# A change to a kernel

A Trainium2 kernel in raw Bass. Each change is traced through the code before it is run; then its result is given, and at the end why.

## The inputs

From the reference program:

~~~python
D_MODEL = 2048
BATCH = 1
SEQ = 256
DEPTH = 1
DEC_BATCH = 8
DEC_SEQ = 16
PAST_LEN = 128
CHUNK = 64
N_META = 16
D_CONV = D_MODEL // 2
CONV_W = 3
D_SSM = D_MODEL // 2
SSM_H = 16
SSM_G = D_SSM // SSM_H
SSM_P = 64
N_EGROUPS = 4
EXPERTS_PER_GROUP = 8
N_EXPERTS = N_EGROUPS * EXPERTS_PER_GROUP
TOP_K_IN_GROUP = 2
D_EXPERT = D_MODEL // 8
EPS = 1e-6
D_IN = 3 * D_CONV + D_SSM + 2 * D_MODEL
DT_MIN = 1e-3
DT_MAX = 1e-1
kernel_name = "gated_conv_s5_hmoe_stream_step"
_drawn_inputs = setup_inputs
def setup_inputs(seed: int = 0) -> dict:
    key = jax.random.key(seed)
    ks = jax.random.split(key, 32)
    f32 = jnp.float32
    nrm = lambda k, shape, scale: jax.random.normal(k, shape, f32) * scale
    n_idx = jnp.arange(SSM_P, dtype=f32)
    log_dt = jax.random.uniform(ks[9], (DEPTH, SSM_G), f32, math.log(DT_MIN), math.log(DT_MAX))
    return {
        "x_prompt": nrm(ks[0], (BATCH, SEQ, D_MODEL), 1.0),
        "x_sample": nrm(ks[1], (DEC_BATCH, DEC_SEQ, D_MODEL), 1.0),
        "state_conv": nrm(ks[2], (DEPTH, DEC_BATCH, CONV_W - 1, D_CONV), 1.0),
        "state_ssm_re": nrm(ks[3], (DEPTH, DEC_BATCH, SSM_G, SSM_P), 0.1),
        "state_ssm_im": nrm(ks[4], (DEPTH, DEC_BATCH, SSM_G, SSM_P), 0.1),
        "meta_tokens": nrm(ks[5], (N_META, D_MODEL), 1.0),
        "norm1": 1.0 + nrm(ks[6], (DEPTH, D_MODEL), 0.02),
        "w_in": nrm(ks[7], (DEPTH, D_MODEL, D_IN), D_MODEL ** -0.5),
        "conv_w": nrm(ks[8], (DEPTH, CONV_W, D_CONV), CONV_W ** -0.5),
        "lam_re": -0.5 + nrm(ks[10], (DEPTH, SSM_G, SSM_P), 0.01),
        "lam_im": math.pi * n_idx + nrm(ks[11], (DEPTH, SSM_G, SSM_P), 0.01),
        "log_dt": log_dt,
        "ssm_b_re": nrm(ks[12], (DEPTH, SSM_G, SSM_P, SSM_H), (2 * SSM_H) ** -0.5),
        "ssm_b_im": nrm(ks[13], (DEPTH, SSM_G, SSM_P, SSM_H), (2 * SSM_H) ** -0.5),
        "ssm_c_re": nrm(ks[14], (DEPTH, SSM_G, SSM_H, SSM_P), (2 * SSM_P) ** -0.5),
        "ssm_c_im": nrm(ks[15], (DEPTH, SSM_G, SSM_H, SSM_P), (2 * SSM_P) ** -0.5),
        "ssm_d": nrm(ks[16], (DEPTH, D_SSM), 1.0),
        "w_glu": nrm(ks[17], (DEPTH, D_SSM, D_SSM), D_SSM ** -0.5),
        "w_conv_out": nrm(ks[18], (DEPTH, D_CONV, D_MODEL), D_CONV ** -0.5),
        "w_ssm_out": nrm(ks[19], (DEPTH, D_SSM, D_MODEL), D_SSM ** -0.5),
        "w_o": nrm(ks[20], (DEPTH, D_MODEL, D_MODEL), D_MODEL ** -0.5),
        "norm2": 1.0 + nrm(ks[21], (DEPTH, D_MODEL), 0.02),
        "w_coarse": nrm(ks[22], (DEPTH, D_MODEL, N_EGROUPS), D_MODEL ** -0.5),
        "w_fine": nrm(ks[23], (DEPTH, D_MODEL, N_EXPERTS), D_MODEL ** -0.5),
        "w_gate": nrm(ks[24], (DEPTH, N_EXPERTS, D_MODEL, D_EXPERT), D_MODEL ** -0.5),
        "w_up": nrm(ks[25], (DEPTH, N_EXPERTS, D_MODEL, D_EXPERT), D_MODEL ** -0.5),
        "w_down": nrm(ks[26], (DEPTH, N_EXPERTS, D_EXPERT, D_MODEL), D_EXPERT ** -0.5),
        "final_norm": 1.0 + nrm(ks[27], (D_MODEL,), 0.02),
    }
def setup_inputs(seed=0):
    import zlib
    import numpy as np
    out = dict(_drawn_inputs(seed))
    spreads = {}
    factors = {}
    for name, (base, spread) in spreads.items():
        noise = np.random.default_rng([zlib.crc32(name.encode()), seed]).standard_normal(out[name].shape)
        drawn = base * np.exp(spread * noise) if base else spread * noise
        out[name] = __import__('jax').numpy.asarray(drawn.astype(out[name].dtype))
    for name, factor in factors.items():
        out[name] = (out[name] * factor).astype(out[name].dtype)
    return out
~~~

## The kernel

This version passes the check below. Parts that the changes do not touch are left out, as marked.

~~~python
from contextlib import ExitStack
import concourse.bass as bass
# ... lines 3 to 8 stand in the diff
ACT = mybir.ActivationFunctionType
AX = mybir.AxisListType
P = 128
L = 16
UW = 256
# ... lines 14 to 20 stand in the diff
PI = 3.141592653589793
PI_SAFE = 3.1415925
FAR = 1 << 20
def build(nc, ins, outs):
    (x_prompt, x_sample, state_conv, state_re, state_im, meta, norm1, w_in, conv_w, lam_re, lam_im, log_dt,
     b_re, b_im, c_re, c_im, ssm_d, w_glu, w_co, w_so, w_o, norm2, w_coarse, w_fine, w_gate, w_up, w_down,
     final_norm) = ins
    (y_prompt, y_sample, nconv_p, nre_p, nim_p, nconv_s, nre_s, nim_s) = outs
    D = w_in.shape[1]
    DH = w_glu.shape[1]
# ... lines 31 to 33 left out
    T = NCH * L
    KD, KH = D // P, DH // P
    NG, NP_, NH = b_re.shape[1], b_re.shape[2], b_re.shape[3]
    NST = NG * NP_ // P
    SPF = NST // KH
    NE = w_gate.shape[1]
    NEG = w_coarse.shape[2]
    EPG = NE // NEG
    NR = NEG + NE
    DE = w_gate.shape[3]
    Q = 4
    TQ = T // Q
    JQ = L // Q
    MORE = -(-T // C)
    NITEM = MORE * NE
# ... lines 49 to 52 left out
    with ctx:
        def sb(name, shape, dt=F32):
            return ctx.enter_context(nc.sbuf_tensor(name, shape, dt))
        def sem(name):
            return ctx.enter_context(nc.semaphore(name))
# ... lines 58 to 61 left out
        tab = dram("tab", (C * NITEM, 2), U32)
# ... lines 63 to 81 left out
        stat = sb("stat", [P, 8, Q])
        base = (nc.sbuf_base + 31) // 32 * 32
        end = nc.sbuf_usable_end
        def at(name, off, shape, dt=F32):
            n = 4
            for s in shape[1:]:
                n *= s
            assert base + off + n <= end, (name, base + off + n, end)
            return nc.alloc_sbuf_tensor_at(name, shape, dt, offset=base + off)
        UNIT = UK * UW
        UB = UNIT * 4
        TB = T * 4
# ... lines 94 to 141 left out
        a_h = a_t + Q * D * 4
        htok = at("htok", a_t, [P, Q, D])
        xt2 = at("xt2", a_h, [P, Q, D])
        assert a_h >= a_xs and a_h + Q * D * 4 <= a_bc + 2 * KH * P * 4
        a_w = a_h + Q * D * 4
        hT = at("hT", a_w, [P, 2, 2, T])
        g2b = at("g2b", a_w + 4 * TB, [P, D])
        a_k = a_w + 4 * TB + D * 4
        SQ1 = D * 3 // 4
        mjunk = at("mjunk", a_m, [P, SQ1])
        mraw_a = at("mraw_a", 6 * 2 * UB, [P, MRAW // 2, UNIT])
        mraw_b = at("mraw_b", a_h, [P, MRAW // 2, UNIT])
        mraw = [t[:, x, :] for t in (mraw_a, mraw_b) for x in range(MRAW // 2)]
        M_ORDER = (1, 2, 0, 3, 4, 5)
# ... lines 156 to 171 stand in the diff
        wk = at("wk", a_k + 1024, [P, 2, Q])
        flag = at("flag", a_k + 1024 + 64, [P, 1], I32)
        wr = at("wr", a_k + 1152, [P, KD, NR])
        xst = at("xst", a_k + 1152 + KD * NR * 4, [P, Q, UW])
        rt = lambda name, off, shape, dt=F32: at(name, a_spl + SPL * UB + off, shape, dt)
        lg = rt("lg", 0, [P, Q, NR])
        cpad = rt("cpad", 1024, [P, Q, 8])
        m8 = rt("m8", 1280, [P, Q, 8])
        i8 = rt("i8", 1536, [P, Q, 8], U32)
        lmask = rt("lmask", 1792, [P, Q, EPG, NEG])
        lfg = rt("lfg", 2816, [P, Q, EPG])
        v8 = rt("v8", 3072, [P, Q, 8])
        j8 = rt("j8", 3328, [P, Q, 8], U32)
# ... lines 185 to 216 stand in the diff
        idn = sem("idn")
        far_in = sem("far_in")
        tab_ok = sem("tab_ok")
# ... lines 220 to 222 left out
        a_in_ = sem("a_in_")
# ... lines 224 to 226 left out
        ptr = sem("ptr")
        ptr_read = sem("ptr_read")
# ... lines 229 to 237 stand in the diff
        loc = sem("loc")
        loc_done = sem("loc_done")
# ... lines 240 to 243 left out
        yw = sem("yw")
        gel_done = sem("gel_done")
# ... lines 246 to 253 stand in the diff
        hrow = [sem("hrow0"), sem("hrow1")]
        res_done, xst_done, wr_done, mg_done = sem("res_done"), sem("xst_done"), sem("wr_done"), sem("mg_done")
        ldx_done, bb_done, ctz, zl_done, f_sq = (sem("ldx_done"), sem("bb_done"), sem("ctz"), sem("zl_done"),
# ... lines 257 to 263 stand in the diff
        g_done = sem("g_done")
        v_done, v_out = sem("v_done"), sem("v_out")
        r_exp, r_arg = sem("r_exp"), sem("r_arg")
# ... lines 267 to 275 stand in the diff
        ix_done = sem("ix_done")
        xg_in = sem("xg_in")
        xg_tr = sem("xg_tr")
        xh_done, xl_done = sem("xh_done"), sem("xl_done")
        silu_done, am_done, a_tr, ah_done, al_done = (sem("silu_done"), sem("am_done"), sem("a_tr"),
                                                      sem("ah_done"), sem("al_done"))
        yo_done, yo_out = sem("yo_done"), sem("yo_out")
# ... lines 283 to 289 stand in the diff
        def ge(eng, s, v):
            if not (isinstance(v, int) and v <= 0):
                eng.wait_ge(s, v)
        class Own:
            def __init__(self, eng, s, start=0):
                self.eng, self.s, self.n, self.base = eng, s, 0, start
            def __call__(self, ins):
                ins.then_inc(self.s, 1)
                self.n += 1
                self.eng.wait_ge(self.s, self.base + self.n)
# ... lines 300 to 314 left out
        NH2, ND2 = KH // 2, KD // 2
# ... lines 316 to 334 left out
        def bcast(v, n):
            return v.rearrange("(a d) -> a d", a=1).to_broadcast([P, n])
# ... lines 337 to 341 left out
        def _(sp):
# ... lines 343 to 390 left out
            def mload(n, src, k):
                s = cursor[0] % MRAW
                cursor[0] += 1
                if isinstance(n, int) and n == 2:
                    sp.wait_ge(htr, ND2)
                    sp.wait_ge(h_ss, 2 * Q)
                if isinstance(n, int) and n == 3:
                    for q in range(Q):
                        sp.wait_ge(v_done, q + 1)
                        sp.dma_start(vbuf[q * TQ:(q + 1) * TQ, :], xt2[0:TQ, q, :]).then_inc(v_out, 16)
                    sp.wait_ge(v_out, 16 * Q)
# ... lines 402 to 422 left out
            load_d(6 * NE - 2, NE - 1)
            sp.wait_ge(yo_out, 16 * NE)
# ... lines 425 to 430 stand in the diff
                        n = e + (ps - 1) * NE
                        sp.wait_ge(o_ye, n + 1)
                        sp.dma_start(ogu[:, 0], w_gate_v[e]).then_inc(o_w, 16)
                        sp.dma_start(ogu[:, 1], w_up_v[e]).then_inc(o_w, 16)
# ... lines 435 to 441 stand in the diff
                for j in range(q * JQ, (q + 1) * JQ):
# ... lines 443 to 453 stand in the diff
        def _(act):
            for r0, src in ((0, norm1[0].rearrange("(k p) -> k p", p=P)),
# ... lines 456 to 464 left out
            def hi(n):
# ... lines 466 to 469 left out
                act.activation(spH[:, s, :], raw[:, s, :], ACT.Copy).then_inc(hi_done, 1)
# ... lines 471 to 476 left out
            def bu_prepare(ft, par):
                ge(act, bu_done, 8 * (ft - 1))
                act.activation(btc[:, par], BT[:, ft], ACT.Copy).then_inc(cpy_done, 1)
                act.activation(usc[:, par], xs[:, ft], ACT.Copy).then_inc(cpy_done, 1)
                ge(act, y_done, ft - 1)
                for half in range(2):
                    p0, c0 = 64 * half, NH * half
                    act.activation(ctc[p0:p0 + 64, par].rearrange("p c (s h) -> p c s h", h=32)[:, :, :, c0:c0 + NH],
                                   CT[p0:p0 + 64, ft], ACT.Copy).then_inc(cpy_done, 1)
            def bu_read_(ft, par):
                for s in range(SPF):
                    for c in range(2):
                        act.wait_ge(bu_done, ft * 8 + 2 * s + c + 1)
                        act.activation(st[:, par, :, c, s, :],
                                       PS[:, B_BU + (2 * s + c) % 3, 0:T].rearrange("p (j h) -> p j h", h=NCH),
                                       ACT.Copy).then_inc(bu_read, 1)
# ... lines 493 to 498 left out
            for q in range(Q):
# ... lines 500 to 502 left out
                act.activation(sq[0:TQ, :], xt[0:TQ, q, :], ACT.Square,
                               accum_out=stat[0:TQ, 0, q:q + 1]).then_inc(ss_done, 1)
# ... lines 505 to 599 left out
            act.dma_start(g2b[:, :], bcast(norm2[0], D)).then_inc(g2_in, 16)
            act.wait_ge(out_in, 16 * 10)
            act.wait_ge(xt2_in, 16 * 3 * L)
            def squares(x, c0, c1):
                for q in range(Q):
                    ge(act, h_ss, Q * x // 4 + q)
                    act.activation(mjunk[0:TQ, 0:c1 - c0], htok[0:TQ, q, c0:c1], ACT.Square,
                                   accum_out=stat[0:TQ, x, q:q + 1]).then_inc(h_ss, 1)
            def w_o_group(i, h, tail):
# ... lines 609 to 612 left out
                act.activation(xst[0:TQ], xt2[0:TQ, :, bass.ds(g * UW, UW)], ACT.Copy).then_inc(xst_done, 1)
# ... lines 614 to 618 left out
                act.activation(hT[:, h], PS[:, 2 * h:2 * h + 2, 0:T], ACT.Copy).then_inc(hT_done, 1)
# ... lines 620 to 630 left out
            act.wait_ge(h_rs, 1)
            act.activation(stat[0:TQ, 2, :], stat[0:TQ, 1, :], ACT.Sqrt).then_inc(a_in_, 1)
            act.wait_ge(rn_done, 1)
            act.wait_ge(g_done, ND2)
# ... lines 635 to 637 left out
            act.wait_ge(r_arg, 1)
            act.activation(cex[0:TQ], cex[0:TQ], ACT.Exp).then_inc(r_exp, 1)
            act.wait_ge(r_arg, 2)
            act.activation(rs[0:TQ, 3, :], rs[0:TQ, 2, :], ACT.Exp).then_inc(r_exp, 1)
            cursor = [0]
            def mhi_(n0, e, s, free=None):
                r = cursor[0] % MRAW
                cursor[0] += 1
                assert n0 % MRAW == r
                act.wait_ge(m_in[r], e * 16 + 16 * ((n0 - r) // MRAW + 1))
                if free is not None:
                    ge(act, *free)
                act.activation(mH[:, s, :], mraw[M_ORDER[r]], ACT.Copy).then_inc(mhi, 1)
# ... lines 651 to 662 stand in the diff
                ge(act, yo_out, e * 16)
                act.activation(yo[0:C, :].rearrange("p (n c) -> p n c", n=4), PS[0:C, 4:8, :],
                               ACT.Copy).then_inc(yo_done, 1)
            def silu(e):
                act.wait_ge(gu_full, e + 1)
                ge(act, am_done, e)
                act.activation(sg[0:C, :], PS[0:C, 0, 0:DE], ACT.Silu).then_inc(silu_done, 1)
            act.wait_ge(htr, ND2)
# ... lines 671 to 673 left out
            def body(e, first, second, last):
# ... lines 675 to 681 stand in the diff
                    y_out(e - 2)
# ... lines 683 to 703 left out
            with act.If(over > 0):
                act.nop().then_inc(o_ye, 1)
                with act.Fori(0, (MORE - 1) * NE) as n:
                    act.wait_ge(o_tr, n + 1)
                    act.activation(oxT[:, :, :].rearrange("p (b k) c -> p b (k c)", b=4), PS[:, 2:6, 0:4 * C],
                                   ACT.Copy).then_inc(o_tc, 1)
                    act.wait_ge(o_gu, n + 1)
                    act.activation(sg[0:C, :], PS[0:C, 0, 0:DE], ACT.Silu).then_inc(o_si, 1)
                    act.wait_ge(o_at, n + 1)
                    act.activation(oaT[:, :, :].rearrange("p k c -> p (k c)"), PS[:, 1, 0:2 * C],
                                   ACT.Copy).then_inc(o_ac, 1)
                    act.wait_ge(o_dn, n + 1)
                    act.activation(yo[0:C, :].rearrange("p (n c) -> p n c", n=4), PS[0:C, 4:8, :],
                                   ACT.Copy).then_inc(o_ye, 1)
            act.nop()
            for q in range(Q):
                act.wait_ge(f_add, q + 1)
                if q:
                    act.wait_ge(f_ss, q)
                act.activation(fsq[0:TQ, q % 2, :], htok[0:TQ, q, :], ACT.Square,
                               accum_out=stat[0:TQ, 4, q:q + 1]).then_inc(f_ss, 1)
                act.wait_ge(f_rs, q + 1)
                act.activation(stat[0:TQ, 6, q:q + 1], stat[0:TQ, 5, q:q + 1], ACT.Sqrt).then_inc(f_sq, 1)
        @block.tensor
        def _(pe):
# ... lines 729 to 862 left out
            def after(g, h, first, last=False):
# ... lines 864 to 870 left out
                for m in range(2):
                    for q in range(Q):
                        ins = pe.matmul(PS[0:TQ, 6, q * NR:(q + 1) * NR], hT[:, h, m, q * TQ:(q + 1) * TQ],
                                        wr[:, 2 * g + m, :], start=first and m == 0 and q == 0, stop=last and m == 1,
                                        skip_group_check=True)
                ins.then_inc(htr, 1)
            def w_o_group(i, h, first):
# ... lines 878 to 893 left out
                for m in range(2):
                    for q in range(Q):
                        ins = pe.matmul(PS[:, 2 * h + m, q * TQ:(q + 1) * TQ], xst[0:TQ, q, m * P:(m + 1) * P],
                                        ident[0:TQ, 0:TQ], start=False, stop=True, skip_group_check=True)
# ... lines 898 to 900 left out
            with pe.Fori(1, ND2 // 2) as i:
# ... lines 902 to 917 stand in the diff
                pe.wait_ge(xg_in, e * 16 + 16)
                for b in range(4):
                    ge(pe, xl_done, 4 * e + b - 1)
                    for k in range(4):
                        ins = pe.transpose(PS[:, 2 + b % 2, k * C:(k + 1) * C],
                                           xg[0:C, (4 * b + k) * P:(4 * b + k + 1) * P], ident[0:C, 0:C])
                    ins.then_inc(xg_tr, 1)
            def gate_up(e, n0):
                pe.wait_ge(xl_done, e * 4 + 4)
                ge(pe, am_done, e)
                for half in range(2):
# ... lines 929 to 935 stand in the diff
                    ins.then_inc(gu_full if half else gu_half, 1)
            def at_(e):
                pe.wait_ge(am_done, e + 1)
                ge(pe, al_done, e)
# ... lines 940 to 942 left out
            def down(e, n0):
                pe.wait_ge(al_done, e + 1)
                ge(pe, yo_done, e)
                pe.wait_ge(mlo, n0 + 2)
                for c in range(4):
# ... lines 948 to 954 stand in the diff
                if not first:
# ... lines 956 to 958 left out
                    xt_(e + 1)
# ... lines 960 to 965 stand in the diff
                body(e, 6 * e - 2, False, False)
# ... lines 967 to 997 left out
        def _(dve):
            slot = [0]
            def lo(n):
# ... lines 1001 to 1003 left out
                dve.tensor_tensor(spL[:, s, :], raw[:, s, :], spH[:, s, :].bitcast(F32),
                                  ALU.subtract).then_inc(lo_done, 1)
# ... lines 1006 to 1009 left out
            TT, TS = dve.tensor_tensor, dve.tensor_scalar
# ... lines 1011 to 1068 left out
            S = lambda i: sm[:, i, :]
# ... lines 1070 to 1114 left out
            kk = [S(16 + c).unsqueeze(2).to_broadcast([P, NST, NH]) for c in range(2)]
# ... lines 1116 to 1244 left out
            for g in range(NH2):
# ... lines 1246 to 1249 left out
                TT(tHL[:, 1, 2 * g:2 * g + 2, :], xs[:, 2 * g:2 * g + 2, :], tHL[:, 0, 2 * g:2 * g + 2, :].bitcast(F32),
                   ALU.subtract).then_inc(gl_done, 1)
# ... lines 1252 to 1254 left out
            dve.nop().then_inc(mg_done, 1)
            def merged_lo(c):
                dve.wait_ge(mh_done, c + 1)
                TT(uHL[:, 1, 4 * c:4 * c + 4, :], mrg[:, 4 * c:4 * c + 4, :], uHL[:, 0, 4 * c:4 * c + 4, :].bitcast(F32),
                   ALU.subtract).then_inc(ml_done, 1)
            def gb_so(i, last=False):
                for h in range(2):
# ... lines 1262 to 1271 left out
                    TT(mrg[:, bass.ds(2 * g, 2), :], mrg[:, bass.ds(2 * g, 2), :], tmp[:, :, :],
                       ALU.add).then_inc(mg_done, 1)
# ... lines 1274 to 1279 left out
            def rows_out(g):
                for m2 in range(2):
                    dve.wait_ge(hrow[m2], g + 1)
                    dve.tensor_copy(htok[0:TQ, :, bass.ds((2 * g + m2) * P, P)],
                                    PS[0:TQ, 4 + m2, :].rearrange("p (q c) -> p q c", q=Q)).then_inc(htk_done, 1)
# ... lines 1285 to 1296 left out
                w_o_group(i, 1, False, False)
            w_o_group(ND2 // 2 - 1, 0, False, False)
# ... lines 1299 to 1349 stand in the diff
                                           op0=ALU.is_ge, op1=ALU.add))
            R(dve.scalar_tensor_tensor(out=r(12, 14), in0=r(14, 16), scalar=-float(C), in1=r(12, 14),
                                       op0=ALU.mult, op1=ALU.add))
            R(dve.scalar_tensor_tensor(out=r(10, 12), in0=r(14, 16), scalar=float(NE), in1=r(10, 12),
                                       op0=ALU.mult, op1=ALU.add))
            R(dve.scalar_tensor_tensor(out=trow[t].rearrange("p q k -> p k q"), in0=r(12, 14), scalar=float(NITEM),
                                       in1=r(10, 12), op0=ALU.mult, op1=ALU.add))
            for kk in range(2):
# ... lines 1358 to 1363 stand in the diff
            R(TS(r(8), r(3), 1.0, None, ALU.add))
# ... lines 1365 to 1370 stand in the diff
                cursor[0] += 1
                dve.wait_ge(mhi, e * 6 + n0 + 1)
                TT(mL[:, s, :], mraw[M_ORDER[rr]], mH[:, s, :].bitcast(F32), ALU.subtract).then_inc(mlo, 1)
# ... lines 1374 to 1386 stand in the diff
                TT(act_[0:C, :], PS[0:C, 0, DE:2 * DE], sg[0:C, :], ALU.mult).then_inc(am_done, 1)
            for s in range(4):
# ... lines 1389 to 1412 left out
            with dve.If(over > 0):
                with dve.Fori(0, (MORE - 1) * NE) as n:
                    dve.wait_ge(o_si, n + 1)
                    TT(act_[0:C, :], PS[0:C, 0, DE:2 * DE], sg[0:C, :], ALU.mult).then_inc(o_am, 1)
# ... lines 1417 to 1426 stand in the diff
                dve.wait_ge(f_sq, q + 1)
                fc(dve.reciprocal(stat[t, 7, q:q + 1], stat[t, 6, q:q + 1]))
                if q == 0:
                    dve.wait_ge(fn_in, 16)
                dve.scalar_tensor_tensor(out=htok[t, q, :], in0=htok[t, q, :], scalar=stat[t, 7, q:q + 1],
                                         in1=fnb[t, :], op0=ALU.mult, op1=ALU.mult).then_inc(f_out, 1)
        @block.gpsimd
        def _(pool):
# ... lines 1435 to 1437 left out
            pool.affine_select(out=ident[:, :], in_=ident[:, :], compare_op=ALU.not_equal, fill=1.0, base=0,
                               pattern=[[-1, P]], channel_multiplier=1).then_inc(idn, 1)
            pool.memset(ctc[:, :, :, :], 0.0).then_inc(ctz, 1)
            pool.memset(farc[:, :], FAR).then_inc(far_in, 1)
            pool.wait_ge(far_in, 1)
            pool.dma_start(tab.rearrange("(s i) v -> s (i v)", i=NITEM), farc[0:C, :]).then_inc(tab_ok, 16)
# ... lines 1444 to 1451 left out
            with pool.Fori(0, KH // 2) as i:
                for par in range(2):
# ... lines 1454 to 1475 left out
                    pool.nop().then_inc(loc_done, 1)
            pool.wait_ge(g2_in, 16)
            for g in range(ND2):
                if g == ND2 - 1:
                    pool.wait_ge(res_done, ND2)
                    pool.memset(one[:, :], 1.0).then_inc(cst, 1)
                    pool.iota(iota_e[:, :], pattern=[[1, NE]], base=0, channel_multiplier=0,
# ... lines 1483 to 1489 stand in the diff
                pool.wait_ge(htk_done, 2 * g + 2)
# ... lines 1491 to 1511 stand in the diff
                                        in_offset=bass.IndirectOffsetOnAxis(ap=idg[0:C, 0:1], axis=0),
                                        bounds_check=T - 1, oob_is_err=False).then_inc(s, 16)
            def scatter(s):
                pool.nop().then_inc(pl, 1)
                pool.indirect_dma_start(out=ybuf[:, :],
                                        out_offset=bass.IndirectOffsetOnAxis(ap=ids[0:C, 1:2], axis=0),
                                        in_=yo[0:C, :], in_offset=None, bounds_check=2 * T - 1,
                                        oob_is_err=False).then_inc(s, 16)
            def gather_e(e):
                ge(pool, xg_in, e * 16)
                pool.tensor_copy(idg[0:C, :], slots[0:C, e, :]).then_inc(ix_done, 1)
                pool.wait_ge(ix_done, e + 1)
                ge(pool, xg_tr, e * 4)
                gather(xg_in)
            def scatter_e(e):
                ge(pool, yo_out, e * 16)
                pool.tensor_copy(ids[0:C, :], slots[0:C, e, :]).then_inc(pst, 1)
# ... lines 1529 to 1535 stand in the diff
                gather_e(e + 1)
# ... lines 1537 to 1556 left out
    ins = [nc.dram_tensor(n, inputs[n].shape, F32, kind="ExternalInput").ap() for n in _INS]
# ... lines 1558 to 1572 left out
~~~

## The check

Each version is built for the chip and then run in the instruction-level simulator with its race detector on. The run must end, and the outputs must be finite and agree with the reference within bounds. A version can fail by a data race, a semaphore race, a deadlock, NaN or inf, wrong values, a read of memory that it has not written, or a refusal by the build. The simulator fills memory that was never written with NaN and refuses most reads of bytes that still belong to an earlier tile.

## Change 1, to the kernel above

~~~diff
--- before.py
+++ after.py
@@ -3,6 +3,7 @@
 from concourse import mybir
 F32 = mybir.dt.float32
 F32R = mybir.dt.float32r
+BF16 = mybir.dt.bfloat16
 U32 = mybir.dt.uint32
 I32 = mybir.dt.int32
 ALU = mybir.AluOpType
@@ -14,7 +15,8 @@
 UK = 8
 RAW, SPL = 2, 2
 MRAW = 6
-C = 68
+C = 52
+CM = 68
 EPS = 1e-6
 TWO_PI_HI = 6.28125
 TWO_PI_LO = 0.0019353071795864769
@@ -156,16 +158,16 @@
         assert 13 * UB >= a_m and 15 * UB <= a_t
         mH = at("mH", 0, [P, 6, UNIT], F32R)
         mL = at("mL", 6 * UB, [P, 6, UNIT], F32R)
-        xTH = at("xTH", a_k + 1152, [P, KD, C], F32R)
-        xTL = at("xTL", a_k + 1152 + KD * C * 4, [P, KD, C], F32R)
-        xg = at("xg", a_h + 24576, [P, D])
+        xTH = at("xTH", a_k + 1152, [P, KD, CM], F32R)
+        xTL = at("xTL", a_k + 1152 + KD * CM * 4, [P, KD, CM], F32R)
+        xg = at("xg", a_w + 4 * TB, [P, D])
         assert 24576 + D * 4 <= Q * D * 4
-        yo = at("yo", a_w + 4 * TB, [P, D])
+        yo = at("yo", a_h + 24576, [P, D])
         a_r = a_w
         sg = at("sg", a_r, [P, DE])
         act_ = at("act_", a_r + 1024, [P, DE])
-        aTH = at("aTH", a_r + 2048, [P, 2, C], F32R)
-        aTL = at("aTL", a_r + 2048 + 1024, [P, 2, C], F32R)
+        aTH = at("aTH", a_r + 2048, [P, 2, CM], F32R)
+        aTL = at("aTL", a_r + 2048 + 1024, [P, 2, CM], F32R)
         slots = at("slots", a_k, [P, NE, 2], U32)
         idg = at("idg", a_k + 512, [P, 2], U32)
         ids = at("ids", a_k + 544, [P, 2], U32)
@@ -185,32 +187,35 @@
         oh4 = rt("oh4", 3584, [P, Q, NEG])
         rs = rt("rs", 4096, [P, 24, Q])
         ek = rt("ek", 5120, [P, 2, Q, NE])
-        esum = rt("esum", 6400, [P, Q, NE])
+        esum = rt("esum", 6400, [P, Q, NE], BF16)
         ep = rt("ep", 7168, [P, 2, Q, NE])
         trow = rt("trow", 8320, [P, Q, 2], U32)
         tval = rt("tval", 8448, [P, Q, 2, 2], U32)
         cex = rt("cex", 8704, [P, Q, NEG])
-        lst = rt("lst", 9216, [P, P])
-        one = rt("one", 9728, [P, P])
+        lst = rt("lst", 9216, [P, P], BF16)
+        one = rt("one", 9728, [P, P], BF16)
         iota_e = rt("iota_e", 10240, [P, NE])
         toki = rt("toki", 10368, [P, Q])
-        cnt = rt("cnt", 10496, [P, NE])
+        tk = rt("tk", 10432, [P, 2, 2, Q])
+        iota_c = rt("iota_c", 10560, [P, C])
+        oc = rt("oc", 10784, [P, 2, Q, C])
+        etok = rt("etok", 12512, [P, 2, Q, NE, 2])
+        efar = rt("efar", 14592, [P, NE * 2])
+        assert 14592 + NE * 8 <= SPL * UB
         ogu = at("ogu", 0, [P, 2, KD, DE])
         odn = at("odn", 2 * KD * DE * 4, [P, 2, D])
         oxT = at("oxT", a_m, [P, KD, C])
         oaT = at("oaT", a_m + KD * C * 4, [P, 2, C])
         oslots = at("oslots", a_m + KD * C * 4 + 2 * C * 4 + 64, [P, NITEM, 2], U32)
-        yk = at("yk", 0, [P, 2, 2, D])
-        fnb = at("fnb", 4 * D * 4, [P, D])
-        fsq = at("fsq", 5 * D * 4, [P, 2, D])
+        yk = at("yk", 0, [P, Q, 2, D])
+        fnb = at("fnb", 2 * Q * D * 4, [P, D])
+        fsq = at("fsq", (2 * Q + 1) * D * 4, [P, 2, D])
         PS = ctx.enter_context(nc.psum_tensor("PS", [P, 8, 512], F32))
         B_BU, B_Y, B_TR = 4, 6, 7
         raw_in = [sem(f"raw_in{s}") for s in range(RAW)]
         hi_done, lo_done, unit_used = sem("hi_done"), sem("lo_done"), sem("unit_used")
-        grp_done = sem("grp_done")
         dve_read = sem("dve_read")
         sig_done = sem("sig_done")
-        idt = sem("idt")
         x_in = [sem(f"x_in{q}") for q in range(Q)]
         prm_in, b_in, c_in, cv_in, wr_in = sem("prm_in"), sem("b_in"), sem("c_in"), sem("cv_in"), sem("wr_in")
         pl = sem("pl")
@@ -229,9 +234,7 @@
         a_mth = sem("a_mth")
         d_mth = sem("d_mth")
         s5_par = sem("s5_par")
-        z_done = sem("z_done")
         t_done, th_done, tl_done = sem("t_done"), sem("th_done"), sem("tl_done")
-        xs_done = sem("xs_done")
         cpy_done = sem("cpy_done")
         bu_done, bu_read = sem("bu_done"), sem("bu_read")
         cf_done = sem("cf_done")
@@ -246,8 +249,6 @@
         yh_done, yl_done = sem("yh_done"), sem("yl_done")
         gp_done, gh_done, gl_done = sem("gp_done"), sem("gh_done"), sem("gl_done")
         mh_done, ml_done = sem("mh_done"), sem("ml_done")
-        nst = sem("nst")
-        nst_read = sem("nst_read")
         out_in = sem("out_in")
         xt2_in = sem("xt2_in")
         hT_done, htr, htk_done = sem("hT_done"), sem("htr"), sem("htk_done")
@@ -257,7 +258,6 @@
                                                  sem("f_sq"))
         pst = sem("pst")
         xgz = sem("xgz")
-        lg_done = sem("lg_done")
         g2_in = sem("g2_in")
         h_ss, h_rs = sem("h_ss"), sem("h_rs")
         rn_done = sem("rn_done")
@@ -267,9 +267,12 @@
         rdc = sem("rdc")
         cst = sem("cst")
         es_done, pos_done = sem("es_done"), sem("pos_done")
+        oc_done, slp_done = sem("oc_done"), sem("slp_done")
+        sl_done = sem("sl_done")
         rt_done = sem("rt_done")
+        rg_done = sem("rg_done")
+        pad_done = sem("pad_done")
         sc_out = [sem(f"sc_out{n}") for n in range(8)]
-        sl_in = sem("sl_in")
         m_in = [sem(f"m_in{s}") for s in range(MRAW)]
         mhi, mlo = sem("mhi"), sem("mlo")
         gu_half, gu_full, dn_done = sem("gu_half"), sem("gu_full"), sem("dn_done")
@@ -283,7 +286,7 @@
         o_w, o_ix, o_x, o_tr, o_tc, o_gu, o_si, o_am, o_at, o_ac, o_dn, o_ye, o_y = [
             sem("ovf_" + n) for n in "w ix x tr tc gu si am at ac dn ye y".split()]
         osl_in = sem("osl_in")
-        yk_in = [sem("yk_in0"), sem("yk_in1")]
+        yk_in = [sem(f"yk_in{q}") for q in range(Q)]
         fn_in = sem("fn_in")
         f_ss, f_add, f_rs, f_out, f_st = sem("f_ss"), sem("f_add"), sem("f_rs"), sem("f_out"), sem("f_st")
         fch = sem("fch")
@@ -425,6 +428,8 @@
             sp.wait_ge(rt_done, 1)
             over = sp.value_load(flag[0:1, 0:1], min_val=0, max_val=1)
             with sp.If(over > 0):
+                for x in range(8):
+                    sp.wait_ge(sc_out[x], 16)
                 sp.dma_start(oslots[0:C, :, :], tab.rearrange("(s i) v -> s i v", i=NITEM)).then_inc(osl_in, 16)
                 for ps in range(1, MORE):
                     with sp.Fori(0, NE) as e:
@@ -435,7 +440,6 @@
                         sp.dma_start(odn[:, :, :], w_down_v[e]).then_inc(o_w, 16)
                 sp.wait_ge(o_y, 16 * (MORE - 1) * NE)
             sp.nop()
-            sp.dma_start(fnb[:, :], bcast(final_norm, D)).then_inc(fn_in, 16)
             yv = ybuf.rearrange("(t k) d -> t k d", k=2)
             def store(q):
                 sp.wait_ge(f_out, q + 1)
@@ -443,11 +447,11 @@
                     for p0, n, dst in rows_of(j, y_prompt[0], y_sample, None):
                         sp.dma_start(dst, htok[p0:p0 + n, q, :]).then_inc(f_st, 16)
             for q in range(Q):
-                ge(sp, f_add, q - 1)
-                sp.dma_start(yk[0:TQ, q % 2], yv[q * TQ:(q + 1) * TQ]).then_inc(yk_in[q % 2], 16)
-                if q:
-                    store(q - 1)
-            store(Q - 1)
+                sp.dma_start(yk[0:TQ, q], yv[q * TQ:(q + 1) * TQ]).then_inc(yk_in[q], 16)
+                if q == 0:
+                    sp.dma_start(fnb[:, :], bcast(final_norm, D)).then_inc(fn_in, 16)
+            for q in range(Q):
+                store(q)
             sp.wait_ge(f_st, 16 * 2 * L)
             sp.wait_ge(out_in, 16 * 10)
         @block.scalar
@@ -651,12 +655,13 @@
             def xh(e):
                 for b in range(4):
                     act.wait_ge(xg_tr, e * 4 + b + 1)
-                    act.activation(xTH[:, 4 * b:4 * b + 4, :].rearrange("p k c -> p (k c)"),
-                                   PS[:, 2 + b % 2, 0:4 * C], ACT.Copy).then_inc(xh_done, 1)
+                    act.activation(xTH[:, 4 * b:4 * b + 4, 0:C],
+                                   PS[:, 2 + b % 2, 0:4 * C].rearrange("p (k c) -> p k c", k=4),
+                                   ACT.Copy).then_inc(xh_done, 1)
             def ah(e):
                 act.wait_ge(a_tr, e + 1)
                 ge(act, dn_done, e)
-                act.activation(aTH[:, :, :].rearrange("p k c -> p (k c)"), PS[:, 1, 0:2 * C],
+                act.activation(aTH[:, :, 0:C], PS[:, 1, 0:2 * C].rearrange("p (k c) -> p k c", k=2),
                                ACT.Copy).then_inc(ah_done, 1)
             def y_out(e):
                 act.wait_ge(dn_done, e + 1)
@@ -675,7 +680,9 @@
                 if not first:
                     ah(e - 1)
                     if second:
-                        act.wait_ge(sl_in, 16)
+                        act.wait_ge(rg_done, 1)
+                        for x in range(8):
+                            act.wait_ge(sc_out[x], 16)
                     for h in range(2):
                         mhi_(2 + h, e, 4 + h, (dn_done, e - 1))
                 if not (first or second):
@@ -902,16 +909,21 @@
                 w_o_group(i, 0, False)
                 w_o_group(i, 1, False)
             after(ND2 - 1, 1, False, True)
-            pe.wait_ge(cst, 4)
+            pe.wait_ge(cst, 5)
             pe.wait_ge(es_done, 1)
+            for r in range(Q):
+                pe.matmul(PS[0:TQ, 7, (r + 1) * NE:(Q + 1) * NE], one[0:TQ, 0:TQ],
+                          esum[0:TQ, r, :].unsqueeze(1).to_broadcast([TQ, Q - r, NE]), start=r == 0,
+                          stop=r == Q - 1, skip_group_check=True)
             for q in range(Q):
-                for r in range(q + 1):
-                    pe.matmul(PS[0:TQ, 7, q * NE:(q + 1) * NE], lst[0:TQ, 0:TQ] if r == q else one[0:TQ, 0:TQ],
-                              esum[0:TQ, r, :], start=r == 0, stop=r == q)
-            for r in range(Q):
-                ins = pe.matmul(PS[0:TQ, 7, Q * NE:(Q + 1) * NE], one[0:TQ, 0:TQ], esum[0:TQ, r, :],
-                                start=r == 0, stop=r == Q - 1)
+                ins = pe.matmul(PS[0:TQ, 7, q * NE:(q + 1) * NE], lst[0:TQ, 0:TQ], esum[0:TQ, q, :], start=q == 0,
+                                stop=True, skip_group_check=True)
             ins.then_inc(pos_done, 1)
+            pe.wait_ge(oc_done, 1)
+            for m in range(2 * Q):
+                ins = pe.matmul(PS[0:C, 6, 0:2 * NE], oc[0:TQ, m // Q, m % Q, :],
+                                etok[0:TQ, m // Q, m % Q].rearrange("p e v -> p (e v)"), start=m == 0, stop=m == 2 * Q - 1)
+            ins.then_inc(slp_done, 1)
             MT = (mH, mL)
             XT, AT = (xTH, xTL), (aTH, aTL)
             def xt_(e):
@@ -929,7 +941,7 @@
                     pe.wait_ge(mlo, n0 + 2 * half + 2)
                     for k in range(UK):
                         for w, a in PASSES:
-                            ins = pe.matmul(PS[0:C, 0, 0:2 * DE], XT[a][:, half * UK + k, :],
+                            ins = pe.matmul(PS[0:CM, 0, 0:2 * DE], XT[a][:, half * UK + k, :],
                                             MT[w][:, 2 * half:2 * half + 2, k * DE:(k + 1) * DE],
                                             start=half == 0 and k == 0 and (w, a) == (0, 0),
                                             stop=half == 1 and k == UK - 1 and (w, a) == PASSES[-1])
@@ -948,7 +960,7 @@
                     for k in range(2):
                         for w, a in PASSES:
                             o = k * (D // 2) + (c % 2) * 512
-                            ins = pe.matmul(PS[0:C, 4 + c, :], AT[a][:, k, :], MT[w][:, 4 + c // 2, o:o + 512],
+                            ins = pe.matmul(PS[0:CM, 4 + c, :], AT[a][:, k, :], MT[w][:, 4 + c // 2, o:o + 512],
                                             start=k == 0 and (w, a) == (0, 0), stop=k == 1 and (w, a) == PASSES[-1])
                 ins.then_inc(dn_done, 1)
             def body(e, n0, first, last):
@@ -960,6 +972,7 @@
                 if not first:
                     down(e - 1, 6 * e + 2)
             xt_(0)
+            pe.wait_ge(pad_done, 4)
             body(0, 0, True, False)
             body(1, 4, False, False)
             with pe.Fori(2, NE - 1) as e:
@@ -1299,51 +1312,60 @@
             w_o_group(ND2 // 2 - 1, 1, False, True)
             rows_out(ND2 - 1)
             R = Own(dve, rdc)
-            dve.wait_ge(h_ss, 2 * Q)
-            R(TT(stat[0:TQ, 0, :], stat[0:TQ, 0, :], stat[0:TQ, 4, :], ALU.add))
-            TS(stat[0:TQ, 1, :], stat[0:TQ, 0, :], 1.0 / D, EPS, ALU.mult, ALU.add).then_inc(h_rs, 1)
-            dve.wait_ge(a_in_, Q + 1)
             t = slice(0, TQ)
             r = lambda a, b=None: rs[t, a, :] if b is None else rs[t, a:b, :]
             bc = lambda ap, n: ap.unsqueeze(2).to_broadcast([TQ, Q, n])
-            dve.reciprocal(stat[t, 3, :], stat[t, 2, :]).then_inc(rn_done, 1)
-            dve.wait_ge(rn_done, 1)
+            flat = lambda ap: ap.rearrange("p a q -> p (a q)")
+            dve.wait_ge(cst, 5)
+            for kk in range(2):
+                R(TS(tk[t, 0, kk, :], toki[t, :], 1.0, None, ALU.add))
+                R(TS(tk[t, 1, kk, :], toki[t, :], 2.0, 1.0 + kk, ALU.mult, ALU.add))
             dve.wait_ge(htr, ND2)
-            R(TT(lg[t], PS[t, 6, 0:Q * NR].rearrange("p (q n) -> p q n", q=Q), bc(stat[t, 3, :], NR), ALU.mult))
+            R(dve.tensor_copy(lg[t], PS[t, 6, 0:Q * NR].rearrange("p (q n) -> p q n", q=Q)))
             R(dve.tensor_reduce(r(0), lg[t, :, 0:NEG], AX.X, ALU.max))
-            TT(cex[t], lg[t, :, 0:NEG], bc(r(0), NEG), ALU.subtract).then_inc(r_arg, 1)
             R(dve.memset(cpad[t], -3.0e38))
             R(dve.tensor_copy(cpad[t, :, 0:NEG], lg[t, :, 0:NEG]))
             for q in range(Q):
                 R(dve.max(m8[t, q], cpad[t, q]))
             for q in range(Q):
                 R(dve.max_index(i8[t, q], m8[t, q], cpad[t, q]))
+            dve.wait_ge(h_ss, 2 * Q)
+            R(TT(stat[t, 0, :], stat[t, 0, :], stat[t, 4, :], ALU.add))
+            TS(stat[t, 1, :], stat[t, 0, :], 1.0 / D, EPS, ALU.mult, ALU.add).then_inc(h_rs, 1)
             R(dve.tensor_copy(r(1), i8[t, :, 0]))
-            dve.wait_ge(cst, 4)
             iot = lambda n: iota_e[t, 0:n].unsqueeze(1).to_broadcast([TQ, Q, n])
             R(TT(oh4[t], iot(NEG), bc(r(1), NEG), ALU.is_equal))
             R(TT(lmask[t], lg[t, :, NEG:].rearrange("p q (g e) -> p q e g", g=NEG),
                  oh4[t].unsqueeze(2).to_broadcast([TQ, Q, EPG, NEG]), ALU.mult))
             R(dve.tensor_reduce(lfg[t], lmask[t], AX.X, ALU.add))
+            dve.wait_ge(a_in_, Q + 1)
+            dve.reciprocal(stat[t, 3, :], stat[t, 2, :]).then_inc(rn_done, 1)
             for q in range(Q):
                 R(dve.max(v8[t, q], lfg[t, q]))
-            TT(r(2), v8[t, :, 1], v8[t, :, 0], ALU.subtract).then_inc(r_arg, 1)
             for q in range(Q):
                 R(dve.max_index(j8[t, q], v8[t, q], lfg[t, q]))
-            R(dve.tensor_copy(r(4), j8[t, :, 0]))
-            R(dve.tensor_copy(r(5), j8[t, :, 1]))
-            for kk in range(2):
-                R(dve.scalar_tensor_tensor(out=r(10 + kk), in0=r(1), scalar=float(EPG), in1=r(4 + kk),
-                                           op0=ALU.mult, op1=ALU.add))
-                R(TT(ek[t, kk], iot(NE), bc(r(10 + kk), NE), ALU.is_equal))
+            R(dve.tensor_copy(r(4, 6), j8[t, :, 0:2].rearrange("p q k -> p k q")))
+            R(dve.scalar_tensor_tensor(out=r(10, 12), in0=r(1).unsqueeze(1).to_broadcast([TQ, 2, Q]),
+                                       scalar=float(EPG), in1=r(4, 6), op0=ALU.mult, op1=ALU.add))
+            R(TT(ek[t].rearrange("p k q e -> p (k q) e"), iota_e[t, :].unsqueeze(1).to_broadcast([TQ, 2 * Q, NE]),
+                 flat(r(10, 12)).unsqueeze(2).to_broadcast([TQ, 2 * Q, NE]), ALU.is_equal))
             TT(esum[t], ek[t, 0], ek[t, 1], ALU.add).then_inc(es_done, 1)
+            for v in range(2):
+                R(TT(etok[t, :, :, :, v].rearrange("p k q e -> p (k q) e"), ek[t].rearrange("p k q e -> p (k q) e"),
+                     flat(tk[t, v]).unsqueeze(2).to_broadcast([TQ, 2 * Q, NE]), ALU.mult))
             dve.wait_ge(pos_done, 1)
             pos = PS[t, 7, 0:Q * NE].rearrange("p (q e) -> p q e", q=Q)
             for kk in range(2):
                 R(TT(ep[t, kk], pos, ek[t, kk], ALU.mult))
-                R(dve.tensor_reduce(r(12 + kk), ep[t, kk], AX.X, ALU.add))
+            R(dve.tensor_reduce(flat(r(12, 14)), ep[t].rearrange("p k q e -> p (k q) e"), AX.X, ALU.add))
+            TT(oc[t].rearrange("p k q c -> p (k q) c"), iota_c[t, :].unsqueeze(1).to_broadcast([TQ, 2 * Q, C]),
+               flat(r(12, 14)).unsqueeze(2).to_broadcast([TQ, 2 * Q, C]), ALU.is_equal).then_inc(oc_done, 1)
             R(dve.tensor_reduce(rs[t, 18, 0:1], PS[t, 7, Q * NE:(Q + 1) * NE], AX.X, ALU.max))
             R(TS(flag[t, :], rs[t, 18, 0:1], float(C), None, ALU.is_gt))
+            dve.wait_ge(slp_done, 1)
+            R(TS(efar[0:C, :], PS[0:C, 6, 0:2 * NE], 0.0, float(FAR + 1), ALU.is_equal, ALU.mult))
+            dve.scalar_tensor_tensor(out=slots[0:C, :, :].rearrange("p e v -> p (e v)"), in0=PS[0:C, 6, 0:2 * NE],
+                                     scalar=-1.0, in1=efar[0:C, :], op0=ALU.add, op1=ALU.add).then_inc(sl_done, 1)
             R(dve.memset(r(14, 16), 0.0))
             for mm in range(1, MORE):
                 R(dve.scalar_tensor_tensor(out=r(14, 16), in0=r(12, 14), scalar=float(C * mm), in1=r(14, 16),
@@ -1358,6 +1380,10 @@
                 R(dve.tensor_copy(tval[t, :, kk, 0], toki[t, :]))
                 R(TS(tval[t, :, kk, 1], toki[t, :], 2.0, float(kk), ALU.mult, ALU.add))
             dve.nop().then_inc(rt_done, 1)
+            R(TT(cex[t], lg[t, :, 0:NEG], bc(r(0), NEG), ALU.subtract))
+            TT(cex[t], cex[t], bc(stat[t, 3, :], NEG), ALU.mult).then_inc(r_arg, 1)
+            R(TT(r(2), v8[t, :, 1], v8[t, :, 0], ALU.subtract))
+            TT(r(2), r(2), stat[t, 3, :], ALU.mult).then_inc(r_arg, 1)
             dve.wait_ge(r_exp, 2)
             R(dve.tensor_reduce(r(6), cex[t], AX.X, ALU.add))
             R(dve.reciprocal(r(7), r(6)))
@@ -1365,6 +1391,7 @@
             R(dve.reciprocal(r(9), r(8)))
             R(TT(wk[t, 0, :], r(9), r(7), ALU.mult))
             R(TT(wk[t, 1, :], wk[t, 0, :], r(3), ALU.mult))
+            dve.nop().then_inc(rg_done, 1)
             cursor = [0]
             def mlo_(n0, e, s):
                 rr = cursor[0] % MRAW
@@ -1374,13 +1401,12 @@
             def xl(e):
                 for b in range(4):
                     dve.wait_ge(xh_done, e * 4 + b + 1)
-                    TT(xTL[:, 4 * b:4 * b + 4, :].rearrange("p k c -> p (k c)"), PS[:, 2 + b % 2, 0:4 * C],
-                       xTH[:, 4 * b:4 * b + 4, :].rearrange("p k c -> p (k c)").bitcast(F32),
-                       ALU.subtract).then_inc(xl_done, 1)
+                    TT(xTL[:, 4 * b:4 * b + 4, 0:C], PS[:, 2 + b % 2, 0:4 * C].rearrange("p (k c) -> p k c", k=4),
+                       xTH[:, 4 * b:4 * b + 4, 0:C].bitcast(F32), ALU.subtract).then_inc(xl_done, 1)
             def al(e):
                 dve.wait_ge(ah_done, e + 1)
-                TT(aTL[:, :, :].rearrange("p k c -> p (k c)"), PS[:, 1, 0:2 * C],
-                   aTH[:, :, :].rearrange("p k c -> p (k c)").bitcast(F32), ALU.subtract).then_inc(al_done, 1)
+                TT(aTL[:, :, 0:C], PS[:, 1, 0:2 * C].rearrange("p (k c) -> p k c", k=2),
+                   aTH[:, :, 0:C].bitcast(F32), ALU.subtract).then_inc(al_done, 1)
             def am(e):
                 dve.wait_ge(silu_done, e + 1)
                 ge(dve, a_tr, e)
@@ -1417,10 +1443,10 @@
             dve.nop()
             fc = Own(dve, fch)
             for q in range(Q):
-                dve.wait_ge(yk_in[q % 2], 16 * (q // 2 + 1))
-                fc(dve.scalar_tensor_tensor(out=htok[t, q, :], in0=yk[t, q % 2, 0, :], scalar=wk[t, 0, q:q + 1],
+                dve.wait_ge(yk_in[q], 16)
+                fc(dve.scalar_tensor_tensor(out=htok[t, q, :], in0=yk[t, q, 0, :], scalar=wk[t, 0, q:q + 1],
                                             in1=htok[t, q, :], op0=ALU.mult, op1=ALU.add))
-                dve.scalar_tensor_tensor(out=htok[t, q, :], in0=yk[t, q % 2, 1, :], scalar=wk[t, 1, q:q + 1],
+                dve.scalar_tensor_tensor(out=htok[t, q, :], in0=yk[t, q, 1, :], scalar=wk[t, 1, q:q + 1],
                                          in1=htok[t, q, :], op0=ALU.mult, op1=ALU.add).then_inc(f_add, 1)
                 dve.wait_ge(f_ss, q + 1)
                 TS(stat[t, 5, q:q + 1], stat[t, 4, q:q + 1], 1.0 / D, EPS, ALU.mult, ALU.add).then_inc(f_rs, 1)
@@ -1483,7 +1509,9 @@
                               allow_small_or_imprecise_dtypes=True).then_inc(cst, 1)
                     pool.iota(toki[:, :], pattern=[[TQ, Q]], base=0, channel_multiplier=1,
                               allow_small_or_imprecise_dtypes=True).then_inc(cst, 1)
-                    pool.wait_ge(cst, 3)
+                    pool.iota(iota_c[:, :], pattern=[[1, C]], base=0, channel_multiplier=0,
+                              allow_small_or_imprecise_dtypes=True).then_inc(cst, 1)
+                    pool.wait_ge(cst, 4)
                     pool.affine_select(out=lst[:, :], in_=one[:, :], compare_op=ALU.is_gt, fill=0.0, base=0,
                                        pattern=[[1, P]], channel_multiplier=-1).then_inc(cst, 1)
                 c = slice(g * UW, (g + 1) * UW)
@@ -1491,21 +1519,11 @@
                 pool.wait_ge(xst_done, g + 1)
                 TT(xt2[0:TQ, :, c], htok[0:TQ, :, c], g2b[0:TQ, c].unsqueeze(1).to_broadcast([TQ, Q, UW]),
                    ALU.mult).then_inc(g_done, 1)
-            pool.wait_ge(tab_ok, 16)
-            pool.wait_ge(rt_done, 1)
-            for q in range(Q):
-                for kk in range(2):
-                    pool.indirect_dma_start(
-                        out=tab[:, :], out_offset=bass.IndirectOffsetOnAxis(ap=trow[0:TQ, q, kk:kk + 1], axis=0),
-                        in_=tval[0:TQ, q, kk, :], in_offset=None, bounds_check=C * NITEM - 1,
-                        oob_is_err=False).then_inc(sc_out[2 * q + kk], 16)
-            pool.wait_ge(v_out, 16 * Q)
+            pool.wait_ge(htr, ND2)
+            for x in (xTH, xTL, aTH, aTL):
+                pool.memset(x[:, :, C:].bitcast(F32), 0.0).then_inc(pad_done, 1)
+            pool.wait_ge(g_done, ND2)
             pool.memset(xg[:, :], 0.0).then_inc(xgz, 1)
-            pool.wait_ge(xgz, 1)
-            for x in range(8):
-                pool.wait_ge(sc_out[x], 16)
-            pool.dma_start(slots[0:C, :, :], tab.rearrange("(s i) v -> s i v", i=NITEM)[:, 0:NE, :]).then_inc(sl_in, 16)
-            pool.wait_ge(sl_in, 16)
             def gather(s):
                 pool.nop().then_inc(pl, 1)
                 pool.indirect_dma_start(out=xg[0:C, :], out_offset=None, in_=vbuf[:, :],
@@ -1529,7 +1547,18 @@
                 pool.wait_ge(pst, e + 1)
                 pool.wait_ge(yo_done, e + 1)
                 scatter(yo_out)
+            pool.wait_ge(xgz, 1)
+            pool.wait_ge(sl_done, 1)
+            pool.wait_ge(v_out, 16 * Q)
             gather_e(0)
+            pool.wait_ge(tab_ok, 16)
+            pool.wait_ge(rt_done, 1)
+            for q in range(Q):
+                for kk in range(2):
+                    pool.indirect_dma_start(
+                        out=tab[:, :], out_offset=bass.IndirectOffsetOnAxis(ap=trow[0:TQ, q, kk:kk + 1], axis=0),
+                        in_=tval[0:TQ, q, kk, :], in_offset=None, bounds_check=C * NITEM - 1,
+                        oob_is_err=False).then_inc(sc_out[2 * q + kk], 16)
             gather_e(1)
             gather_e(2)
             with pool.Fori(2, NE - 1) as e:
~~~

### Trace

1. Hunks in order.
 - `BF16` is added; `C = 52`, `CM = 68`.
 - `xTH`/`xTL`/`aTH`/`aTL` are now sized by CM; `xg` and `yo` swap places.
 - `esum`, `lst`, `one` become bf16; `tk`, `iota_c`, `oc`, `etok`, `efar` are new; `yk` gets Q slots, so `fnb` and `fsq` move.
 - Semaphores: several removed; `oc_done`, `slp_done`, `sl_done`, `rg_done`, `pad_done` are new; `sl_in` goes; `yk_in` becomes four.
 - SP: waits on `sc_out` in the overflow branch; `yk` loads are issued up front.
 - ACT: `xh`, `ah` write 0:C; new waits in `body`.
 - PE: position matmuls on bank 7 are regrouped; slot matmuls on bank 6; gate/up and down use CM columns; `pad_done` wait.
 - DVE: routing is reordered, `slots` computed on chip.
 - Pool: `iota_c`, pad memsets, table scatters after the first gather.

2. Sizes. Tokens: 16 + 256 + 8·16 = 400, so T = 400, TQ = 100, MORE = 8, NITEM = 256. In the `rt` area: `toki` ends at 10384, `tk` 10432–10496, `iota_c` 10560–10768, `oc` 10784–12448, `etok` 12512–14560, `efar` 14592–14848, under 2·8192. No overlap. `yk` takes 65536 bytes, `fnb` 8192, `fsq` 16384: 90112, inside the 98304 bytes of `mH` plus `mL`. SP loads `yk` and `fnb` after `sp.wait_ge(yo_out, 16 * NE)`, when the expert matmuls have finished. Closed.

3. Does the `xg`/`yo` swap overwrite live bytes? `xg` now lies on `g2b`; its memset follows `pool.wait_ge(g_done, ND2)`. `yo` lies at the end of `xt2`; `vbuf` stores from `xt2` are covered by `pool.wait_ge(v_out, 16 * Q)` before `gather_e(0)`, and `yo` is written only after `dn_done`, behind that gather. `mraw_b` occupies 3·8192 = 24576 bytes from `a_h`, ending where `yo` starts. Closed.

4. Padding. Columns 52–67 of the four operand tiles are zeroed after `pool.wait_ge(htr, ND2)`, when `wr`, `xst` and `hT` are no longer read. PE waits `pad_done` 4 before `body(0...)`; there are four memsets. `xh`, `xl`, `ah`, `al` write only 0:C. Closed.

5. `cst`: `one`, `iota_e`, `toki`, `iota_c` make 4, then `pool.wait_ge(cst, 4)`, then `lst` makes 5. PE and DVE wait 5. `lst` keeps column > partition, so `lst.T @ esum` is an exclusive prefix count. bf16 holds 0 and 1 exactly; both operands of those matmuls are bf16. Closed.

6. Bank 7, first loop, by hand with NE = 32.
 r=0: columns 32–159, `start=r == 0` true; the four blocks receive `esum[0]`, bits set.
 r=1: columns 64–159, start false: adds `esum[1]`.
 r=2: columns 96–159. r=3: columns 128–159.
 Block q then holds the sum of the earlier quarters, and block 4 the total. Right so far.

7. Second loop: `PS[0:TQ, 7, q * NE:(q + 1) * NE], lst..., esum[0:TQ, q, :], start=q == 0`.
 q=0 carries start on columns 0–31 of the same bank. Does this clear the bits of columns 32–159? The Trainium skill's PSUM page says a `first_mm` matmul clears the bits, not the data, over the whole 2 KiB bank for the quadrants written. Output partitions 0–99 touch all four quadrants, so every bit from step 6 is cleared.
 q=1, start false, columns 32–63: the bit is clear, so the product overwrites. The total of quarter 0 is lost. q=2 and q=3 fare the same way. Block 4 keeps its data.
 Could the clear be confined to the written columns? The router matmuls on bank 6 use `start=first and m == 0 and q == 0`, and q = 1..3 begin in their own columns without start. They rely on the bank-wide clear. The finding stands: `pos` counts only within a token's own quarter.

8. Consequence for slots. 800 assignments over 32 experts average 25 each, spread over four quarters. For one expert, the first token of quarter 0 and the first of quarter 1 both get pos 0. Both have a one in `oc[..., 0]`, and the slot matmul adds `etok`: (t1+1) + (t2+1). `slots` then holds t1+t2+1 and a false scatter row. Neither token has its own slot. Higher slots, which should have held later tokens, stay FAR.

9. What do these slots do? `gather` has `bounds_check=T - 1, oob_is_err=False` and `scatter` `bounds_check=2 * T - 1, oob_is_err=False`, so large sums are skipped and small ones hit wrong rows. Many of the 800 rows of `ybuf` receive no scatter. With the right slots every row is written once by the main or overflow pass, so no fill is needed. The `flag` uses the still-correct total in block 4, and an overflow pass works from the same `pos`, so it does not generally recover those rows.

10. At the end `sp.dma_start(yk[0:TQ, q], yv[q * TQ:(q + 1) * TQ])` reads all rows of `ybuf`. Rows never written hold the simulator's NaN. Whether the left-out lines fill `ybuf` is not visible; with a fill the same fault would show as wrong values.

11. Could the collisions show earlier as a race? The eight scatters into `tab` are not ordered with each other, and colliding `trow` values make their rows coincide. Whether the detector follows run-time indices on these is not shown; this remains a possibility, not certain.

12. Remaining places. Bank 6: `lg` is copied before `oc_done`, so the slot matmul follows the read. DVE reads bank 7 for `flag` before waiting `slp_done`; later `down` writes come behind `sl_done` through the gather. `slots` arithmetic is sound for a correct sum: −1, or FAR+1−1 when empty. ACT reaches both Exp instructions without needing `rg_done`, and the scatters wait `rt_done`, which DVE raises before `r_exp`. No cycle.

13. Weighing. The certain fault on every schedule is the start flag of the q=0 position matmul, which clears bits that q=1..3 need. Slots collide, output rows are never scattered, and the combine most likely meets NaN. Wrong finite values come second, a reported race on `tab` third.

Verdict before the run: it produces NaN or inf (chance of passing: 4 in 100).

### Result

The version failed with a data race.

~~~text
RaceCondition: Single-core race (core 0)
WRITE(tab) without proper synchronization with prior op WRITE(tab) that updates sc_out1 to 16, but this WRITE only waited on sc_out1 >= 0. Both are SDMA packets (numbered per (queue, engine) ring, over the whole run, in the order their producers registered them): prior is packet #15 on SWDGE queue 0 (qPoolDynamic) engine 0; current is packet #16 on SWDGE queue 0 (qPoolDynamic) engine 1: different SDMA engines of one queue, and nothing but a waited semaphore orders packets across engines. Remedy: wait the earlier DMA's semaphore before issuing the later one, or keep every packet of one destinat [cut]
Prior Instruction I-9218 :  PL DMACopy out=[dt.uint32@tab_set:[[2, 13312], [1, 2]]] in=[dt.uint32@tval_121_set+2:[[16, 100], [1, 2]], dt.uint32@trow_120_set+1:[[8, 100], [1, 1]], R[Pool_val_13311_9216]] queue=qPoolDynamic mode=Copy oob_is_err=False cce_op=AluOpType.bypass single_packet=False ant_dge_precooked=False  update:S[sc_out1]+=16
Current Instruction I-9221 :  PL DMACopy out=[dt.uint32@tab_set:[[2, 13312], [1, 2]]] in=[dt.uint32@tval_121_set+4:[[16, 100], [1, 2]], dt.uint32@trow_120_set+2:[[8, 100], [1, 1]], R[Pool_val_13311_9219]] queue=qPoolDynamic mode=Copy oob_is_err=False cce_op=AluOpType.bypass single_packet=False ant_dge_precooked=False  update:S[sc_out2]+=16
~~~

## Trying a fix

Step 7 found this fault: the q=0 start in bank 7 reduces `pos` to a count within the quarter. Thus rows of `trow` coincide across quarters: the message's `sc_out1` scatter (q=0, kk=1, packet #15) and `sc_out2` scatter (q=1, kk=0, packet #16) write `tab` unordered.

~~~diff
--- before.py
+++ after.py
@@ -917,5 +917,5 @@
                           stop=r == Q - 1, skip_group_check=True)
             for q in range(Q):
-                ins = pe.matmul(PS[0:TQ, 7, q * NE:(q + 1) * NE], lst[0:TQ, 0:TQ], esum[0:TQ, q, :], start=q == 0,
+                ins = pe.matmul(PS[0:TQ, 7, q * NE:(q + 1) * NE], lst[0:TQ, 0:TQ], esum[0:TQ, q, :], start=False,
                                 stop=True, skip_group_check=True)
             ins.then_inc(pos_done, 1)
~~~

The r=0 start clears the whole bank, then sets columns 32 to 159. Without a second start, q=0 overwrites its clear columns and q=1 to 3 add to the earlier quarters' sums. Each assignment regains its own row of `tab`, so the scatters are disjoint. No space or count changes. The remaining risk is a hidden fault in the overflow pass at C = 52 or in left-out lines; the printed waits look complete, so passing is likely. Chance of passing: 87 in 100.

The patched version passed the check.

The run confirms that one changed flag, `start=False` on the `lst` matmuls, clears the report and any later failure; the patched version was not run on a chip. It cures the fault: no order is added, and the regrouped matmuls and late scatters stay. Running the `lst` loop first with its q=0 start, and the `one` loop without a start, would also do by the code, but was not run.

## Why change 1 failed

The Trainium skill's PSUM page decides it: a matmul with start clears the written-bits of the whole 2 KiB bank in the quadrants written, and a later one without start overwrites where a bit is clear. Before the change each block's start came only after the previous block was finished, so rows were distinct and the unordered scatters safe. A chip would be harmed too: the same bit rule loses the counts.

The trace in hindsight. Steps 6 to 8 reached the defect. Step 11 went wrong in weight: it left "Whether the detector follows run-time indices on these is not shown", and step 13 ranked the race third.

The passing code above settles that question. It issued the eight `pool.indirect_dma_start` scatters, each with `out=tab[:, :]` and its own `sc_out[2 * q + kk]`, with no wait between them, and passed with the race detector on. A detector going only by the whole `tab` pattern would have flagged it, so coinciding rows are what had to matter.

Step 10's NaN needs the `yk` loads, which come after `sp.wait_ge(yo_out, 16 * NE)`. The scatters come right after `gather_e(0)`, long before, so the race is met first. Whether NaN would have followed was not run. The patched version leaves the scatters as unordered as they were and passes.

To carry over. When matmuls sharing a PSUM bank and quadrant are regrouped, check that no later start flag there clears the bits of a sum that is still open; a start on the first matmul alone is safe where the groups use disjoint columns. When their result indexes unordered scatters, check whether a wrong count makes two scatters hit one row before any output is read.
